# A change to a kernel

A Trainium2 kernel in raw Bass. Each change is traced through the code before it is run; then its result is given, and at the end why.

## The inputs

From the reference program:

~~~python
D_MODEL = 1024
BATCH = 1
SEQ = 256
DEPTH = 2
RMS_EPS = 1e-6
L2_EPS = 1e-6
NEG_INF = -1e30
DN_HEADS = 4
DN_HEAD_DIM = 128
DN_WIDTH = DN_HEADS * DN_HEAD_DIM
DN_CONV = 4
DN_CHUNK = 64
SC_GROUPS = 4
SC_WIDTH = SC_GROUPS * 128
SC_CONV = 3
SWA_Q_HEADS = 16
SWA_KV_HEADS = 2
SWA_HEAD_DIM = 64
SWA_WINDOW = 128
SWA_BLOCK = 128
FFN_DIM = 3584
N_EXPERTS = 8
TOP_K = 2
EXPERT_DIM = 3584
EVEN_IN_SIZES = (DN_WIDTH, DN_WIDTH, DN_WIDTH,
                 DN_WIDTH,
                 DN_HEADS, DN_HEADS,
                 SC_WIDTH, SC_WIDTH, SC_WIDTH)
EVEN_IN = sum(EVEN_IN_SIZES)
EVEN_MIX = DN_WIDTH + SC_WIDTH
ODD_IN_SIZES = (SWA_Q_HEADS * SWA_HEAD_DIM, SWA_KV_HEADS * SWA_HEAD_DIM, SWA_KV_HEADS * SWA_HEAD_DIM)
ODD_IN = sum(ODD_IN_SIZES)
ODD_MIX = SWA_Q_HEADS * SWA_HEAD_DIM
kernel_name = "hybrid_deltanet_shortconv_swa_moe"
_drawn_inputs = setup_inputs
def setup_inputs(seed: int = 0) -> dict:
    key = jax.random.key(seed)
    ks = iter(jax.random.split(key, 32))
    f32 = jnp.float32
    ne = (DEPTH + 1) // 2
    no = DEPTH // 2
    def dense(shape, fan_in):
        return jax.random.normal(next(ks), shape, f32) * (fan_in ** -0.5)
    def gain(shape):
        return 1.0 + 0.05 * jax.random.normal(next(ks), shape, f32)
    x = jax.random.normal(next(ks), (BATCH, SEQ, D_MODEL), f32)
    a_init = jax.random.uniform(next(ks), (ne, DN_HEADS), f32, 1.0, 16.0)
    dt = jnp.exp(jax.random.uniform(next(ks), (ne, DN_HEADS), f32,
                                    float(np.log(1e-3)), float(np.log(1e-1))))
    return {
        "x": x,
        "ev_norm1": gain((ne, D_MODEL)),
        "ev_w_in": dense((ne, D_MODEL, EVEN_IN), D_MODEL),
        "ev_conv_qkv": dense((ne, DN_CONV, 3 * DN_WIDTH), DN_CONV),
        "ev_a_log": jnp.log(a_init),
        "ev_dt_bias": dt + jnp.log(-jnp.expm1(-dt)),
        "ev_o_norm": gain((ne, DN_HEAD_DIM)),
        "ev_conv_sc": dense((ne, SC_CONV, SC_WIDTH), SC_CONV),
        "ev_w_out": dense((ne, EVEN_MIX, D_MODEL), EVEN_MIX),
        "ev_norm2": gain((ne, D_MODEL)),
        "ev_ffn_w1": dense((ne, D_MODEL, FFN_DIM), D_MODEL),
        "ev_ffn_w3": dense((ne, D_MODEL, FFN_DIM), D_MODEL),
        "ev_ffn_w2": dense((ne, FFN_DIM, D_MODEL), FFN_DIM),
        "od_norm1": gain((no, D_MODEL)),
        "od_w_in": dense((no, D_MODEL, ODD_IN), D_MODEL),
        "od_q_norm": gain((no, SWA_HEAD_DIM)),
        "od_k_norm": gain((no, SWA_HEAD_DIM)),
        "od_sinks": 0.5 * jax.random.normal(next(ks), (no, SWA_Q_HEADS), f32),
        "od_w_out": dense((no, ODD_MIX, D_MODEL), ODD_MIX),
        "od_norm2": gain((no, D_MODEL)),
        "od_router": dense((no, D_MODEL, N_EXPERTS), D_MODEL),
        "od_moe_w1": dense((no, N_EXPERTS, D_MODEL, EXPERT_DIM), D_MODEL),
        "od_moe_w3": dense((no, N_EXPERTS, D_MODEL, EXPERT_DIM), D_MODEL),
        "od_moe_w2": dense((no, N_EXPERTS, EXPERT_DIM, D_MODEL), EXPERT_DIM),
    }
def setup_inputs(seed=0):
    import zlib
    import numpy as np
    out = dict(_drawn_inputs(seed))
    spreads = {}
    factors = {'od_q_norm': 2.837, 'od_k_norm': 2.747, 'od_sinks': 16.594}
    for name, (base, spread) in spreads.items():
        noise = np.random.default_rng([zlib.crc32(name.encode()), seed]).standard_normal(out[name].shape)
        drawn = base * np.exp(spread * noise) if base else spread * noise
        out[name] = __import__('jax').numpy.asarray(drawn.astype(out[name].dtype))
    for name, factor in factors.items():
        out[name] = (out[name] * factor).astype(out[name].dtype)
    return out
~~~

## The kernel

This version passes the check below. Parts that the changes do not touch are left out, as marked.

~~~python
from contextlib import ExitStack
import numpy as np
import concourse.bass as bass
from concourse import mybir
F32 = mybir.dt.float32
F32R = mybir.dt.float32r
I32 = mybir.dt.int32
ALU = mybir.AluOpType
ACT = mybir.ActivationFunctionType
AX = mybir.AxisListType
P = 128
D = 1024
T = 256
TT = T // P
KD = D // P
H = 4
GW = 512
F = 3584
NF = F // GW
FC = GW // P
NE = 8
CAP = P
QH, KVH, HD = 16, 2, 64
GRP = QH // KVH
UNIT = KD * GW
HALF = UNIT // 2
NS = 3
EPS = 1e-6
NEG = -1e30
LEVELS = 7
U_Q, U_K, U_V, U_CG, U_XIN, U_BG, U_Z, U_OUT0, U_FFN = 0, 1, 2, 3, 4, 5, 6, 7, 9
# ... lines 32 to 34 left out
U_MOE = U_ROUTER + 1
U_PASS = 3 * NF * NE
EVEN_COL = {U_Q: 0, U_K: 512, U_V: 1024, U_Z: 1536, U_BG: 2056, U_CG: 2568, U_XIN: 3080}
C_ID, C_UI, C_US, C_ONE, C_IOTA, C_MAIN = 0, 128, 256, 384, 512, 640
# ... lines 39 to 57 left out
def band(t, k, n):
    return t[:, 0:k * n].rearrange("p (k n) -> p k n", k=k)
def build_program(nc, a, out, upto=4, dbg=None):
    with ExitStack() as ctx:
        def sb(name, shape, dt=F32):
            return ctx.enter_context(nc.sbuf_tensor(name, shape, dt))
        def sem(names):
            return [ctx.enter_context(nc.semaphore(n)) for n in names.split()]
        raw = [sb(f"raw{s}", [P, UNIT]) for s in range(NS)]
# ... lines 67 to 78 left out
        ident, upper, strict, ones, iota = (cst[:, c:c + P] for c in (C_ID, C_UI, C_US, C_ONE, C_IOTA))
        def view(t, at, *shape):
            v = t[:, at:at + int(np.prod(shape))]
            if len(shape) == 1:
                return v
            names = "abcd"[:len(shape)]
            return v.rearrange(f"p ({' '.join(names)}) -> p {' '.join(names)}",
                               **{k: s for k, s in zip(names[1:], shape[1:])})
        def ar(at, *shape):
            return view(arena, at, *shape)
        def sm(at, *shape):
            return view(small, at, *shape)
        def over_heads(x, n=H):
            return x.unsqueeze(1).to_broadcast([P, n, x.shape[1]])
        def along(x, n):
            return x.unsqueeze(2).to_broadcast([P, x.shape[1], n])
        xn = ar(0, TT, D)
# ... lines 96 to 117 stand in the diff
        kT = ar(5120, KVH, T)
        masks = ar(5632, 2, P)
        hsq = ar(5888, TT, QH + KVH, HD)
        prob = [ar(5888 + 1024 * n, 1024) for n in range(2)]
# ... lines 122 to 133 left out
        beta, gdec, Gc = sm(24, TT, H), sm(32, TT, H), sm(40, TT, H)
        pre, ey, eb, t4, t5, t6 = (sm(48 + 8 * n, TT, H) for n in range(6))
        kd, kg = sm(96, H), sm(100, H)
        alog, dtb, onorm = sm(104, H), sm(108, H), sm(112, 1)
# ... lines 138 to 143 left out
        ps = [ctx.enter_context(nc.psum_tensor(f"ps{n}", [P, GW], F32)) for n in range(8)]
        H1, H3, TP, Y = ps[0:2], ps[2:4], ps[4:6], ps[6:8]
        def heads(t):
            return t[:, :].rearrange("p (h i) -> p h i", i=P)
        def pairs(t):
            return t[:, :].rearrange("p (k t) -> p k t", k=2)
        raw_full = sem("raw_full0 raw_full1 raw_full2")
        hi_ready, lo_ready, unit_used = sem("hi_ready lo_ready unit_used")
        dve_step, act_step = sem("dve_step act_step")
        x_in, cst_in, par_in, wab_in, lev_in, gain_in, x_again, mask_in = sem(
            "x_in cst_in par_in wab_in lev_in gain_in x_again mask_in")
        n_sq, n_ms, n_rt, xn_ready, hT_ps, hThi_ready, hT_ready = sem(
            "n_sq n_ms n_rt xn_ready hT_ps hThi_ready hT_ready")
        out_ps, out_added = sem("out_ps out_added")
        sil_ready, a_ready, aT_ps, aThi_ready, aTlo_ready, y_done, y_added = sem(
            "sil_ready a_ready aT_ps aThi_ready aTlo_ready y_done y_added")
        steps = {"dve": 0, "act": 0}
        def linker(eng, name, s):
            def link(ins):
                steps[name] += 1
                ins.then_inc(s, 1)
                eng.wait_ge(s, steps[name])
            return link
        def load(sp, u, s, dst, src):
            if not (isinstance(u, int) and u < NS):
                sp.wait_ge(lo_ready, 2 * (u - NS + 1))
            sp.dma_start(dst, src).then_inc(raw_full[s], 16)
# ... lines 171 to 177 left out
        def split_lo(dve, u, s, size=UNIT, halves=(0, 1)):
            for h in halves:
                part = slice(h * size // 2, (h + 1) * size // 2)
                dve.wait_ge(hi_ready, 2 * u + h + 1)
                dve.tensor_tensor(wlo[s][:, part], raw[s][:, part], whi[s][:, part].bitcast(F32),
                                  ALU.subtract).then_inc(lo_ready, 1)
        def hi_u(act, u, size=UNIT):
            split_hi(act, u, u % NS, u // NS, size)
        def lo_u(dve, u, size=UNIT):
            split_lo(dve, u, u % NS, size)
# ... lines 188 to 191 left out
        def tokens_by_columns(pe, u, to, tile, n=GW, s=None, left=None, fresh=None):
# ... lines 193 to 202 left out
        def act_norm(act, n, src, between=()):
# ... lines 204 to 214 left out
        def dve_norm(dve, n, link, before=(), between=()):
# ... lines 216 to 228 left out
        def dve_transposed(dve, n0):
            for b in range(4):
                dve.wait_ge(hThi_ready, n0 + b + 1)
                dve.tensor_tensor(hTlo[:, 2 * b:2 * b + 2, :], pairs(ps[b]),
                                  hThi[:, 2 * b:2 * b + 2, :].bitcast(F32), ALU.subtract).then_inc(hT_ready, 1)
# ... lines 234 to 253 left out
        w1f, w3f = (a[n][0].rearrange("(k p) n -> p k n", p=P) for n in ("ev_ffn_w1", "ev_ffn_w3"))
# ... lines 255 to 257 left out
        def ffn_col(w):
            return lambda i: w[:, :, bass.ds(i * GW, GW)]
        def moe_col(w, e):
            return lambda i: w[bass.ds(e, 1), :, :, bass.ds(i * GW, GW)].rearrange("e p k n -> p (e k) n")
# ... lines 262 to 271 stand in the diff
            with sp.Fori(2, NF) as i:
                load(sp, u0 + 3 * i - 1, 2, band(raw[2], KD, GW), w1(i))
                load(sp, u0 + 3 * i, 0, band(raw[0], KD, GW), w3(i))
                load(sp, u0 + 3 * i + 1, 1, band(raw[1], FC, D), w2(i - 1))
            load(sp, u0 + 3 * NF - 1, 2, band(raw[2], FC, D), w2(NF - 1))
        def act_silu(act, tiles, u, g):
# ... lines 278 to 280 left out
            for t in range(tiles):
                act.activation(sil[:, t, :], H1[t][:, :], ACT.Silu).then_inc(sil_ready, 1)
        def act_aT(act, tiles, g):
            for t in range(tiles):
                act.wait_ge(aT_ps, g + t + 1)
                act.copy(aThi[:, t], TP[t][:, :].rearrange("p (c i) -> p c i", c=FC)).then_inc(aThi_ready, 1)
# ... lines 287 to 291 left out
        def dve_aT(dve, tiles, g):
            for t in range(tiles):
                dve.wait_ge(aThi_ready, g + t + 1)
                dve.tensor_tensor(aTlo[:, t], TP[t][:, :].rearrange("p (c i) -> p c i", c=FC),
                                  aThi[:, t].bitcast(F32), ALU.subtract).then_inc(aTlo_ready, 1)
        def pe_up(pe, u, s, to, tiles, left=None, fresh=None):
# ... lines 298 to 313 left out
        (pads, wab_hi, wab_lo, ab_done, proj_taken, gates_in, gates_exp, g_ready, gc_ps,
         conv_done, silu_done, l2_sq, l2_ps, l2_ms, l2_rt, l2_done, row_ready, row_ps, eG_ready,
         diff_ready, dec_exp, nat_ps, nat_ready, kk_ps, kk_taken, qdec_ready, tri_init, aoff_ready,
         m1_ps, m1_ready, upd_ps, T_ready, B_ready, u_ps, u_ready, s1_ps, s1_ready, ws_ps, vnew_ready,
         o_ps, o_sq, o_ssq, o_ms, o_rt, mix_ready, mix_hi, mix_lo) = sem(
            "pads wab_hi wab_lo ab_done proj_taken gates_in gates_exp g_ready gc_ps "
            "conv_done silu_done l2_sq l2_ps l2_ms l2_rt l2_done row_ready row_ps eG_ready "
# ... lines 321 to 337 stand in the diff
                act.dma_start(gain, a["ev_norm1"].to_broadcast([P, D])).then_inc(gain_in, 16)
                act.dma_start(wab.rearrange("p (k n) -> p k n", k=KD),
                              column_block(a["ev_w_in"][0], 4 * GW, 2 * H)).then_inc(wab_in, 16)
                act.dma_start(small[:, 104:320], a["params"]).then_inc(par_in, 16)
                act_norm(act, 0, (x_in, 16))
                act.wait_ge(wab_in, 16)
                act.copy(wabhi[:, :], wab).then_inc(wab_hi, 1)
                for u in (U_Q, U_K, U_V):
                    hi_u(act, u)
                act.wait_ge(xn_ready, 2)
                act.dma_start(lev, a["consts"][:, C_LEV:C_MASK].rearrange("p (n i) -> p n i", i=P)).then_inc(lev_in, 16)
# ... lines 349 to 355 stand in the diff
                act.activation(alog, alog, ACT.Exp).then_inc(gates_exp, 1)
                act.wait_ge(pads, 1)
                for n in range(3):
                    take(n, conv_in[n][:, :, 3:3 + T])
# ... lines 360 to 410 stand in the diff
                    act.copy(hThi[:, 4 * n:4 * n + 4, :], x).then_inc(mix_hi, 1)
                act.dma_start(gain, a["ev_norm2"].to_broadcast([P, D])).then_inc(gain_in, 16)
                for u in (U_FFN, U_FFN + 1):
                    hi_u(act, u)
            @block.vector
            def _(dve):
# ... lines 417 to 422 left out
                dve.tensor_tensor(wablo[:, :], wab, wabhi[:, :].bitcast(F32), ALU.subtract).then_inc(wab_lo, 1)
                lo_u(dve, U_Q)
                dve.wait_ge(ab_done, 1)
                dve.tensor_copy(ab_chan, ps[1][0:2 * H, 0:T]).then_inc(ab_rows, 1)
# ... lines 427 to 446 left out
                link(dve.scalar_tensor_tensor(gdec, t6, -1.0, over_heads(alog, TT), ALU.mult, ALU.mult))
                link(dve.tensor_scalar(eb, eb, 1.0, None, ALU.add))
                dve.reciprocal(beta, eb).then_inc(g_ready, 1)
                dve.wait_ge(gc_ps, 1)
# ... lines 451 to 456 stand in the diff
                    steps["dve"] += H
                    dve.wait_ge(dve_step, steps["dve"])
                    for j in range(1, taps):
                        for c in range(H):
                            ins = dve.scalar_tensor_tensor(dst[:, c, :], src[:, c, j:j + T], w[:, c, j:j + 1],
                                                           dst[:, c, :], ALU.mult, ALU.add)
                            if j < taps - 1:
                                ins.then_inc(dve_step, 1)
                        if j < taps - 1:
                            steps["dve"] += H
                            dve.wait_ge(dve_step, steps["dve"])
                    return ins
                for n, x in enumerate((Q, K, V)):
                    dve.wait_ge(proj_taken, 2 * n + 2)
                    conv(x, conv_in[n], convw[:, H * n:H * n + H], 4).then_inc(conv_done, 1)
                    if n < 2:
                        lo_u(dve, U_XIN + n)
                dve.wait_ge(proj_taken, 8)
                dve.wait_ge(unit_used, 5)
                for b in range(2):
# ... lines 477 to 562 stand in the diff
                                      ALU.subtract).then_inc(mix_lo, 1)
                lo_u(dve, U_FFN)
                dve.wait_ge(x_again, 16)
                for n in range(4):
# ... lines 567 to 569 left out
                    dve.wait_ge((out_ps, unit_used)[t], (h + 1, U_OUT0 + h + 1)[t])
                    x = xres[:, t, h * GW:h * GW + GW]
                    dve.tensor_tensor(x, x, ps[n][:, :], ALU.add).then_inc(out_added, 1)
            @block.tensor
            def _(pe):
# ... lines 575 to 579 left out
                for k in range(KD):
                    ins = product(pe, ps[1][0:2 * H, 0:T], wh[:, k], wl[:, k], hThi[:, k, :], hTlo[:, k, :],
                                  k == 0, k == KD - 1)
                ins.then_inc(ab_done, 1)
# ... lines 584 to 599 stand in the diff
                    ins = pe.transpose(ps[0][:, t * 2 * H:(t + 1) * 2 * H], ab_chan[:, t * P:t * P + P],
                                       ident[0:2 * H, 0:2 * H])
                ins.then_inc(ab_done, 1)
                project(1)
                pe.wait_ge(g_ready, 1)
# ... lines 605 to 688 stand in the diff
                    for t in range(TT):
                        ins = tokens_by_columns(pe, u, ps[2 * h + t][:, :], t)
                        ins.then_inc((out_ps, unit_used)[t], 1)
        if upto >= 2:
          with nc.Block() as block:
            u0, n0 = U_FFN, U_FFN // NS
# ... lines 695 to 704 left out
            def _(act):
                act_norm(act, 1, (out_added, 4))
                act_silu(act, TT, u0, 0)
                with act.Fori(1, NF) as i:
                    w1, w3, w2 = unit_of(i)
# ... lines 710 to 721 left out
            def _(dve):
# ... lines 723 to 737 left out
                def step(i, last):
                    w1, w3, w2 = unit_of(i)
# ... lines 740 to 759 left out
            def _(pe):
# ... lines 761 to 773 left out
                def step(i):
                    w1, w3, w2 = unit_of(i)
# ... lines 776 to 788 left out
        if upto >= 3:
# ... lines 790 to 792 left out
          with nc.Block() as block:
# ... lines 794 to 799 left out
            def _(act):
# ... lines 801 to 823 left out
                for j in range(8):
# ... lines 825 to 827 left out
                    for h in range(4):
                        hh = 4 * g + h
                        at = place(h) * keys
# ... lines 831 to 927 left out
            def _(pe):
# ... lines 929 to 948 left out
                def scores(j):
# ... lines 950 to 952 left out
                    for h in range(4):
                        hh = 4 * g + h
                        rows = slice(HD * (hh % 2), HD * (hh % 2) + HD)
                        keys = P * (1 + t)
                        at = (h // 2) * keys
# ... lines 958 to 969 left out
                def values(j):
# ... lines 971 to 974 left out
                    for h in range(4):
                        hh = 4 * g + h
                        to = ps[6 + hh // 8][:, (hh % 8) * HD:(hh % 8) * HD + HD]
# ... lines 978 to 1011 left out
        if upto >= 4:
          GATHER = [H1[1], H3[1]]
          SCATTER = [H1[1], H3[1], H1[1], H3[1]]
# ... lines 1015 to 1019 left out
          with nc.Block() as block:
            out_t = out[0].rearrange("(t p) d -> p t d", p=P)
            def units(q, e, i):
                u0 = U_MOE + U_PASS * q + 3 * NF * e
# ... lines 1024 to 1068 left out
            def _(act):
# ... lines 1070 to 1080 left out
                def step(q, e, i, before_w3=None, before_aT=None, split_w1=True):
                    n0 = uses(q, e)
                    w1, w3, w2 = units(q, e, i)
# ... lines 1084 to 1122 left out
            def _(dve):
# ... lines 1124 to 1202 left out
                def step(q, e, i, first=None, scat=None, after_gate=None):
                    w1, w3, w2 = units(q, e, i)
# ... lines 1205 to 1231 left out
                def moe(q):
                    n0 = NE * q
# ... lines 1234 to 1254 left out
            def _(pe):
# ... lines 1256 to 1294 left out
                def scatter(n, part):
# ... lines 1296 to 1298 left out
                    for j in part:
# ... lines 1300 to 1302 left out
                        to = SCATTER[j][:, :]
# ... lines 1304 to 1353 left out
    row = lambda v: np.broadcast_to(np.asarray(v).reshape(1, -1), (P, np.asarray(v).size))
# ... lines 1355 to 1372 left out
~~~

## The check

Each version is built for the chip and then run in the instruction-level simulator with its race detector on. The run must end, and the outputs must be finite and agree with the reference within bounds. A version can fail by a data race, a semaphore race, a deadlock, NaN or inf, wrong values, a read of memory that it has not written, or a refusal by the build. The simulator fills memory that was never written with NaN and refuses most reads of bytes that still belong to an earlier tile.

## Change 1, to the kernel above

~~~diff
--- before.py
+++ after.py
@@ -96,22 +96,24 @@
         gain = ar(2048, D)
         Q, K, V = ar(0, H, T), ar(1024, H, T), ar(2048, H, T)
         conv_in = [ar(3072 + H * (3 + T) * n, H, 3 + T) for n in range(3)]
-        l2 = ar(3072, 2, GW)
+        sq = [ar(6180, H, T), ar(3072, H, T)]
         KN = ar(3072, 2, H, P)
         Vn = ar(4096, TT, H, P)
-        attnT = ar(5120, TT, H, P)
+        attnT = view(raw[0], 0, TT, H, P)
+        Achunk = view(raw[0], TT * GW, TT, H, P)
         zs = ar(6180, H, T)
         ysc = ar(7204, H, T)
         cgx = ar(8228, H, 2 + T)
-        Achunk = [ar(2048, H, P), ar(2560, H, P)]
-        Tm, Bm = ar(8228, H, P), ar(8740, H, P)
-        Aoff, M1 = ar(9252, H, P), ar(9764, H, P)
         osq = ar(8228, 2, GW)
         S1 = ar(1024, H, P)
         wT = ar(1536, H, P)
         lev = xres[:, 0, 0:LEVELS * P].rearrange("p (n i) -> p n i", i=P)
         rowbuf = [xres[:, 1, n * GW:(n + 1) * GW].rearrange("p (h i) -> p h i", h=H) for n in range(2)]
-        eG = rowbuf[1]
+        Tm, Bm = (ar(8228, H, P), ar(2048, H, P)), (ar(8740, H, P), ar(2560, H, P))
+        Aoff, M1 = (ar(9252, H, P), ar(5120, H, P)), (ar(9764, H, P), rowbuf[0])
+        eG = ar(5632, H, P)
+        rr = sm(320, 2, TT, H)
+        bk, so, so2, om, orr = (sm(336 + 8 * n, TT, H) for n in range(5))
         qkv = ar(0, TT, D + 2 * KVH * HD)
         qT = ar(2560, KD, T)
         kdup = ar(4608, TT, KVH, 2, HD)
@@ -262,10 +264,11 @@
         ffn_down = lambda i: w2f[bass.ds(i, 1)].rearrange("b p c n -> p (b c) n")
         def moe_down(e):
             return lambda i: w2m[bass.ds(e * NF + i, 1)].rearrange("b p c n -> p (b c) n")
-        def first_loads(sp, u0, w1, w3):
-            load(sp, u0, 0, band(raw[0], KD, GW), w1(0))
-            load(sp, u0 + 1, 1, band(raw[1], KD, GW), w3(0))
-            load(sp, u0 + 2, 2, band(raw[2], KD, GW), w1(1))
+        def first_loads(sp, u0, w1, w3, order=(0, 1, 2)):
+            for n in order:
+                load(sp, u0 + n, n, band(raw[n], KD, GW), (w1(0), w3(0), w1(1))[n])
+                if order[0] and n == 2:
+                    sp.wait_ge(o_ps, 2)
         def swiglu_loads(sp, u0, w1, w3, w2):
             load(sp, u0 + 3, 0, band(raw[0], KD, GW), w3(1))
             load(sp, u0 + 4, 1, band(raw[1], FC, D), w2(0))
@@ -321,17 +324,22 @@
             "diff_ready dec_exp nat_ps nat_ready kk_ps kk_taken qdec_ready tri_init aoff_ready "
             "m1_ps m1_ready upd_ps T_ready B_ready u_ps u_ready s1_ps s1_ready ws_ps vnew_ready "
             "o_ps o_sq o_ssq o_ms o_rt mix_ready mix_hi mix_lo")
-        PROJ = [ps[4:6], ps[6:8]]
+        PROJ = [ps[4:6], ps[6:8], ps[0:2]]
+        O = [ps[4], ps[6]]
         ab_chan = ar(9400 + KD * 2 * H, T)[0:2 * H]
         ab_rows, = sem("ab_rows")
+        BANKS = [0, 1, 0, 1, 0, 1, 2]
         PAIR = [slice(0, 2), slice(2, 4)]
+        NAT = [4, 5, 2, 3]
+        BLOCKS = [(t, b) for t in range(TT) for b in range(2)]
+        brow_taken, = sem("brow_taken")
         with nc.Block() as block:
             @block.sync
             def _(sp):
                 sp.dma_start(xres[:, :, :], a["x"][0].rearrange("(t p) d -> p t d", p=P)).then_inc(x_in, 16)
                 for u in range(U_FFN):
                     load(sp, u, u % NS, *even_unit(u))
-                first_loads(sp, U_FFN, ffn_col(w1f), ffn_col(w3f))
+                first_loads(sp, U_FFN, ffn_col(w1f), ffn_col(w3f), order=(1, 2, 0))
             @block.scalar
             def _(act):
                 act.dma_start(cst[:, :], a["consts"][:, 0:C_MAIN]).then_inc(cst_in, 16)
@@ -349,7 +357,7 @@
                 def take(n, dst):
                     act.wait_ge(unit_used, n + 1)
                     for b in range(2):
-                        act.copy(dst[:, PAIR[b], :], pairs(PROJ[n % 2][b])).then_inc(proj_taken, 1)
+                        act.copy(dst[:, PAIR[b], :], pairs(PROJ[BANKS[n]][b])).then_inc(proj_taken, 1)
                 act.wait_ge(gates_in, 1)
                 act.activation(ey, ey, ACT.Exp).then_inc(gates_exp, 1)
                 act.activation(eb, eb, ACT.Exp).then_inc(gates_exp, 1)
@@ -360,51 +368,46 @@
                     hi_u(act, U_CG + n)
                 take(3, cgx[:, :, 2:2 + T])
                 hi_u(act, U_Z)
-                for n, x in enumerate((Q, K, V)):
+                for n, x in enumerate((Q, K)):
                     act.wait_ge(conv_done, n + 1)
                     act.activation(x, x, ACT.Silu).then_inc(silu_done, 1)
+                for n, x in enumerate((Q, K)):
+                    act.wait_ge(silu_done, n + 1)
+                    act.activation(sq[n], x, ACT.Square).then_inc(l2_sq, 1)
+                act.wait_ge(conv_done, 3)
+                act.activation(V, V, ACT.Silu).then_inc(silu_done, 1)
+                for t in range(TT):
+                    act.wait_ge(diff_ready, t + 1)
+                    act.activation(attnT[:, t], attnT[:, t], ACT.Exp).then_inc(dec_exp, 1)
+                act.activation(kd, kd, ACT.Exp).then_inc(dec_exp, 1)
+                act.activation(kg, Gc[:, 1, :], ACT.Exp).then_inc(dec_exp, 1)
+                act.wait_ge(l2_ms, 1)
+                act.activation(rr, rr, ACT.Sqrt).then_inc(l2_rt, 1)
+                act.activation(eG, heads(ps[3]), ACT.Exp).then_inc(eG_ready, 1)
+                for u in (U_OUT0, U_OUT0 + 1):
+                    hi_u(act, u)
                 act.wait_ge(unit_used, 7)
                 for b in range(2):
-                    act.activation(zs[:, PAIR[b], :], pairs(PROJ[0][b]), ACT.Silu).then_inc(proj_taken, 1)
-                for n, x in enumerate((Q, K)):
-                    act.wait_ge(silu_done, n + 1)
-                    if n:
-                        act.wait_ge(l2_done, 1)
-                    act.activation(l2.rearrange("p a b -> p (a b)"), x.rearrange("p h t -> p (h t)"),
-                                   ACT.Square).then_inc(l2_sq, 1)
-                    act.wait_ge(l2_ms, n + 1)
-                    act.activation(l2, l2, ACT.Sqrt).then_inc(l2_rt, 1)
-                for t in range(TT):
-                    act.wait_ge(diff_ready, t + 1)
-                    act.activation(attnT[:, t], attnT[:, t], ACT.Exp).then_inc(dec_exp, 1)
-                    if t == 0:
-                        act.activation(kd, kd, ACT.Exp).then_inc(dec_exp, 1)
-                        act.activation(kg, Gc[:, 1, :], ACT.Exp).then_inc(dec_exp, 1)
-                act.wait_ge(row_ps, 4)
-                act.activation(eG, heads(ps[1]), ACT.Exp).then_inc(eG_ready, 1)
-                for u in (U_OUT0, U_OUT0 + 1):
-                    hi_u(act, u)
-                for t in range(TT):
-                    for n in range(LEVELS):
-                        for b in range(2):
-                            act.wait_ge(m1_ps, 2 * (LEVELS * t + n) + b + 1)
-                            act.copy(M1[:, PAIR[b]], heads(ps[b])[:, 0:2]).then_inc(m1_ready, 1)
-                    if t == 0:
-                        act.wait_ge(u_ps, 1)
-                        act.copy(Vn[:, 0], heads(ps[6])).then_inc(u_ready, 1)
-                        act.wait_ge(s1_ps, 1)
-                        act.copy(S1, heads(ps[7])).then_inc(s1_ready, 1)
+                    act.activation(zs[:, PAIR[b], :], pairs(PROJ[2][b]), ACT.Silu).then_inc(proj_taken, 1)
+                for t, b in BLOCKS:
+                    act.wait_ge(tri_init, 2 * t + b + 1)
+                    act.copy(Tm[t][:, PAIR[b]], heads(ps[4 + 2 * t + b])[:, PAIR[0]]).then_inc(T_ready, 1)
+                for n in range(1, LEVELS):
+                    for t, b in BLOCKS:
+                        act.wait_ge(m1_ps, 4 * (n - 1) + 2 * t + b + 1)
+                        act.copy(M1[t][:, PAIR[b]], heads(ps[2 * t + b])[:, PAIR[0]]).then_inc(m1_ready, 1)
+                act.wait_ge(u_ps, 1)
+                act.copy(Vn[:, 0], heads(ps[0])).then_inc(u_ready, 1)
                 act.wait_ge(u_ps, 3)
-                act.copy(wT, heads(ps[7])).then_inc(u_ready, 1)
-                act.copy(Vn[:, 1], heads(ps[6])).then_inc(u_ready, 1)
+                act.copy(wT, heads(ps[2])).then_inc(u_ready, 1)
+                act.wait_ge(s1_ps, 1)
+                act.copy(S1, heads(ps[3])).then_inc(s1_ready, 1)
                 for t in range(TT):
                     act.wait_ge(o_ps, t + 1)
-                    act.activation(osq[:, t, :], ps[2 + t][:, :], ACT.Square).then_inc(o_sq, 1)
-                act.wait_ge(o_ms, 2)
-                act.activation(osq, osq, ACT.Sqrt).then_inc(o_rt, 1)
-                act.wait_ge(eG_ready, 1)
-                act.wait_ge(qdec_ready, 1)
-                act.wait_ge(aoff_ready, 4 * LEVELS)
+                    act.activation(osq[:, t, :], O[t][:, :], ACT.Square).then_inc(o_sq, 1)
+                    act.wait_ge(o_ms, t + 1)
+                    act.activation(om[:, t, :], om[:, t, :], ACT.Sqrt).then_inc(o_rt, 1)
+                act.wait_ge(row_ps, 6)
                 act.dma_start(xres[:, :, :], a["x"][0].rearrange("(t p) d -> p t d", p=P)).then_inc(x_again, 16)
                 act.wait_ge(mix_ready, 2)
                 for n, x in enumerate((Q, ysc)):
@@ -451,6 +454,10 @@
                 dve.wait_ge(g_ready, 1)
                 link(dve.tensor_copy(Gc, ps[0][:, 32:32 + 2 * H].rearrange("p (t n) -> p t n", t=TT)))
                 lo_u(dve, U_CG)
+                def row(n, src, tri):
+                    dve.tensor_tensor(rowbuf[n % 2], over_heads(tri), along(src, P), ALU.mult).then_inc(row_ready, 1)
+                for t in range(TT):
+                    row(t, gdec[:, t, :], upper)
                 def conv(dst, src, w, taps):
                     for c in range(H):
                         dve.tensor_scalar(dst[:, c, :], src[:, c, 0:T], w[:, c, 0:1], None, ALU.mult).then_inc(dve_step, 1)
@@ -477,86 +484,104 @@
                     x = cgx[:, PAIR[b], 2:2 + T]
                     dve.tensor_tensor(x, x, pairs(PROJ[0][b]), ALU.mult).then_inc(proj_taken, 1)
                 lo_u(dve, U_Z)
+                dve.wait_ge(lo_ready, 2 * U_Z + 2)
+                for t in range(TT):
+                    dve.wait_ge(row_ps, t + 1)
+                    link(dve.tensor_tensor(attnT[:, t], heads(ps[2 + t]), along(Gc[:, t, :], P), ALU.subtract))
+                    if t == 0:
+                        link(dve.tensor_tensor(kd, heads(ps[2])[:, :, P - 1], Gc[:, 0, :], ALU.subtract))
+                    dve.tensor_scalar(attnT[:, t], attnT[:, t], 0.0, None, ALU.min).then_inc(diff_ready, 1)
+                dve.wait_ge(l2_ps, 1)
+                dve.tensor_scalar(rr, ps[0][:, 64:64 + 4 * H].rearrange("p (a t h) -> p a t h", a=2, t=TT), EPS, None,
+                                  ALU.add).then_inc(l2_ms, 1)
                 dve.wait_ge(proj_taken, 10)
                 link(conv(ysc, cgx, scw, 3))
+                dve.wait_ge(l2_rt, 1)
+                link(dve.reciprocal(rr, rr))
+                rq, rk = rr[:, 0], rr[:, 1]
+                link(dve.tensor_tensor(bk, beta, rk, ALU.mult))
+                for t in range(TT):
+                    row(t, bk[:, t, :], ident)
+                dve.wait_ge(dec_exp, 4)
+                link(dve.tensor_tensor(kg, kg, beta[:, 1, :], ALU.mult))
+                link(dve.tensor_tensor(kg, kg, rk[:, 1, :], ALU.mult))
+                link(dve.tensor_tensor(kd, kd, rk[:, 0, :], ALU.mult))
+                link(dve.tensor_scalar(so, rq, float(P) ** -0.5, None, ALU.mult))
+                link(dve.tensor_tensor(so2, so, so, ALU.mult))
+                link(dve.tensor_scalar(so2, so2, 1.0 / P, None, ALU.mult))
+                for t in range(TT):
+                    link(dve.tensor_tensor(attnT[:, t], attnT[:, t], over_heads(upper), ALU.mult))
+                    link(dve.tensor_tensor(attnT[:, t], attnT[:, t], along(rk[:, t, :], P), ALU.mult))
+                    dve.tensor_tensor(Achunk[:, t], attnT[:, t], over_heads(strict), ALU.mult).then_inc(dve_step, 1)
+                    steps["dve"] += 1
                 dve.wait_ge(unit_used, 6)
                 for b in range(2):
                     x = ysc[:, PAIR[b], :]
                     dve.tensor_tensor(x, x, pairs(PROJ[1][b]), ALU.mult).then_inc(proj_taken, 1)
-                for n, x in enumerate((Q, K)):
-                    dve.wait_ge(l2_ps, 2 * n + 2)
-                    for b in range(2):
-                        ins = dve.tensor_scalar(l2[:, b, :], ps[2 * n + b][:, :], EPS, None, ALU.add)
-                    ins.then_inc(l2_ms, 1)
-                    dve.wait_ge(l2_rt, n + 1)
-                    link(dve.reciprocal(l2, l2))
-                    dve.scalar_tensor_tensor(x.rearrange("p h t -> p (h t)"), x.rearrange("p h t -> p (h t)"),
-                                             float(P) ** -0.5 if n == 0 else 1.0,
-                                             l2.rearrange("p a b -> p (a b)"), ALU.mult, ALU.mult).then_inc(l2_done, 1)
-                for n in range(4):
-                    src, tri = ((gdec, upper), (beta, ident))[n // 2]
-                    if n >= 2:
-                        dve.wait_ge(row_ps, n - 1)
-                    dve.tensor_tensor(rowbuf[n % 2], over_heads(tri), along(src[:, n % 2, :], P),
-                                      ALU.mult).then_inc(row_ready, 1)
-                for t in range(TT):
-                    dve.wait_ge(row_ps, t + 1)
-                    link(dve.tensor_tensor(attnT[:, t], heads(ps[t]), along(Gc[:, t, :], P), ALU.subtract))
-                    if t == 0:
-                        link(dve.tensor_tensor(kd, heads(ps[0])[:, :, P - 1], Gc[:, 0, :], ALU.subtract))
-                    dve.tensor_scalar(attnT[:, t], attnT[:, t], 0.0, None, ALU.min).then_inc(diff_ready, 1)
-                dve.wait_ge(dec_exp, 3)
-                link(dve.tensor_tensor(kg, kg, beta[:, 1, :], ALU.mult))
+                for t in range(TT):
+                    dve.wait_ge(row_ps, 3 + t)
+                    dve.tensor_tensor(Achunk[:, t], heads(ps[t]), Achunk[:, t], ALU.mult).then_inc(brow_taken, 1)
                 for n, (dst, scale) in enumerate(((KN[:, 0], kd), (KN[:, 1], kg), (Vn[:, 0], beta[:, 0, :]),
                                                   (Vn[:, 1], beta[:, 1, :]))):
                     dve.wait_ge(nat_ps, n + 1)
-                    dve.tensor_tensor(dst, heads(ps[4 + n]), along(scale, P), ALU.mult).then_inc(nat_ready, 1)
-                dve.wait_ge(row_ps, 4)
-                for t in range(TT):
-                    dve.wait_ge(dec_exp, 1 if t == 0 else 4)
-                    link(dve.tensor_tensor(attnT[:, t], attnT[:, t], over_heads(upper), ALU.mult))
+                    dve.tensor_tensor(dst, heads(ps[NAT[n]]), along(scale, P), ALU.mult).then_inc(nat_ready, 1)
+                dve.wait_ge(brow_taken, 2)
+                dve.wait_ge(lev_in, 16)
+                def off(n, t, b):
+                    return dve.tensor_tensor(Aoff[t][:, PAIR[b]], Achunk[:, t, PAIR[b]], over_heads(lev[:, n], 2),
+                                             ALU.mult)
+                for t in range(TT):
+                    dve.wait_ge(kk_ps, 2 * t + 1)
+                    link(dve.tensor_tensor(Achunk[:, t], heads(ps[NAT[2 * t]]), Achunk[:, t], ALU.mult))
+                    for b in range(2):
+                        link(off(0, t, b))
+                        dve.tensor_tensor(Bm[t][:, PAIR[b]], over_heads(ident, 2), Aoff[t][:, PAIR[b]],
+                                          ALU.subtract).then_inc(B_ready, 1)
+                for t in range(TT):
                     dve.wait_ge(kk_ps, 2 * t + 2)
-                    link(dve.tensor_tensor(Achunk[t], heads(ps[4 + 2 * t]), attnT[:, t], ALU.mult))
-                    link(dve.tensor_tensor(Achunk[t], heads(ps[2 + t]), Achunk[t], ALU.mult))
-                    link(dve.tensor_tensor(Achunk[t], Achunk[t], over_heads(strict), ALU.mult))
-                    dve.tensor_tensor(attnT[:, t], heads(ps[5 + 2 * t]), attnT[:, t], ALU.mult).then_inc(kk_taken, 1)
+                    dve.tensor_tensor(attnT[:, t], heads(ps[NAT[2 * t + 1]]), attnT[:, t], ALU.mult).then_inc(kk_taken, 1)
+                for t, b in BLOCKS:
+                    dve.wait_ge(B_ready, 2 * t + b + 1)
+                    off(1, t, b).then_inc(aoff_ready, 1)
                 dve.wait_ge(eG_ready, 1)
                 dve.tensor_tensor(Q[:, :, P:T], Q[:, :, P:T], eG, ALU.mult).then_inc(qdec_ready, 1)
-                for u in (U_OUT0, U_OUT0 + 1):
-                    lo_u(dve, u)
-                dve.wait_ge(lev_in, 16)
-                for t in range(TT):
-                    if t:
-                        dve.wait_ge(u_ps, 1)
-                    dve.tensor_copy(Tm, over_heads(ident)).then_inc(T_ready, 2)
-                    dve.tensor_copy(Bm, over_heads(ident)).then_inc(B_ready, 2)
-                    for n in range(LEVELS):
-                        j = LEVELS * t + n
-                        for b in range(2):
-                            if j:
-                                dve.wait_ge(m1_ps, 2 * (j - 1) + b + 1)
-                            dve.tensor_tensor(Aoff[:, PAIR[b]], Achunk[t][:, PAIR[b]], over_heads(lev[:, n], 2),
-                                              ALU.mult).then_inc(aoff_ready, 1)
-                        for b in range(2):
-                            dve.wait_ge(upd_ps, 2 * j + b + 1)
-                            dve.wait_ge(T_ready, 2 * (j + t) + b + 1 if n else 2 * (j + t) + 2)
-                            dve.tensor_tensor(Tm[:, PAIR[b]], Tm[:, PAIR[b]], heads(ps[2 + b])[:, 0:2],
+                for n in range(1, LEVELS):
+                    if n < LEVELS - 1:
+                        for t, b in BLOCKS:
+                            dve.wait_ge(m1_ps, 4 * (n - 1) + 2 * t + b + 1)
+                            off(n + 1, t, b).then_inc(aoff_ready, 1)
+                    if 2 <= n <= 5:
+                        u = U_OUT0 + n // 4
+                        split_lo(dve, u, u % NS, halves=(n % 2,))
+                    for t, b in BLOCKS:
+                        j = 4 * (n - 1) + 2 * t + b
+                        dve.wait_ge(upd_ps, j + 1)
+                        if n < LEVELS - 1:
+                            dve.wait_ge(T_ready, j + 1)
+                            dve.tensor_tensor(Tm[t][:, PAIR[b]], Tm[t][:, PAIR[b]], heads(ps[4 + 2 * t + b])[:, PAIR[0]],
                                               ALU.subtract).then_inc(T_ready, 1)
-                            dve.wait_ge(B_ready, 2 * (j + t) + b + 1 if n else 2 * (j + t) + 2)
-                            dve.tensor_tensor(Bm[:, PAIR[b]], Bm[:, PAIR[b]], heads(ps[4 + b])[:, 0:2],
-                                              ALU.subtract).then_inc(B_ready, 1)
+                        dve.wait_ge(B_ready, j + 1)
+                        dve.tensor_tensor(Bm[t][:, PAIR[b]], Bm[t][:, PAIR[b]], heads(ps[4 + 2 * t + b])[:, PAIR[1]],
+                                          ALU.subtract).then_inc(B_ready, 1)
+                dve.wait_ge(u_ps, 2)
+                link(dve.tensor_copy(Vn[:, 1], heads(ps[1])))
                 dve.wait_ge(ws_ps, 1)
-                dve.wait_ge(u_ready, 3)
-                dve.tensor_tensor(Vn[:, 1], Vn[:, 1], heads(ps[0]), ALU.subtract).then_inc(vnew_ready, 1)
+                dve.tensor_tensor(Vn[:, 1], Vn[:, 1], heads(ps[5]), ALU.subtract).then_inc(vnew_ready, 1)
+                dve.wait_ge(proj_taken, 14)
                 for t in range(TT):
                     dve.wait_ge(o_ssq, t + 1)
-                    dve.tensor_scalar(osq[:, t, :], ps[4 + t][:, :], 1.0 / P, EPS, ALU.mult, ALU.add).then_inc(o_ms, 1)
-                dve.wait_ge(o_rt, 1)
-                link(dve.reciprocal(osq, osq))
-                for t in range(TT):
-                    link(dve.tensor_tensor(osq[:, t, :], osq[:, t, :], ps[2 + t][:, :], ALU.mult))
-                    dve.scalar_tensor_tensor(Q[:, :, t * P:t * P + P], osq[:, t, :].rearrange("p (h i) -> p h i", h=H),
-                                             onorm, zs[:, :, t * P:t * P + P], ALU.mult, ALU.mult).then_inc(mix_ready, 1)
+                    link(dve.tensor_tensor(om[:, t, :], ps[7][:, t * H:t * H + H], so2[:, t, :], ALU.mult))
+                    dve.tensor_scalar(om[:, t, :], om[:, t, :], EPS, None, ALU.add).then_inc(o_ms, 1)
+                    x = Q[:, :, t * P:t * P + P]
+                    link(dve.scalar_tensor_tensor(x, heads(O[t]), onorm, zs[:, :, t * P:t * P + P], ALU.mult, ALU.mult))
+                    dve.wait_ge(o_rt, t + 1)
+                    link(dve.reciprocal(orr[:, t, :], om[:, t, :]))
+                    link(dve.tensor_tensor(orr[:, t, :], orr[:, t, :], so[:, t, :], ALU.mult))
+                    row(t, orr[:, t, :], ident)
+                for t in range(TT):
+                    dve.wait_ge(row_ps, 5 + t)
+                    x = Q[:, :, t * P:t * P + P]
+                    dve.tensor_tensor(x, x, heads(ps[t]), ALU.mult).then_inc(mix_ready, 1)
                 for n, x in enumerate((Q, ysc)):
                     dve.wait_ge(mix_hi, n + 1)
                     dve.tensor_tensor(hTlo[:, 4 * n:4 * n + 4, :], x, hThi[:, 4 * n:4 * n + 4, :].bitcast(F32),
@@ -584,16 +609,21 @@
                 def project(n):
                     u = n
                     if n >= 2:
-                        pe.wait_ge(proj_taken, 2 * (n - 1))
+                        pe.wait_ge(proj_taken, 2 * (n - 1) if n < U_Z else 2 * n)
                     wh, wl = band(whi[u % NS], KD, GW), band(wlo[u % NS], KD, GW)
                     pe.wait_ge(lo_ready, 2 * u + 2)
                     for c in range(H):
                         ch = slice(c * P, c * P + P)
-                        to = pairs(PROJ[n % 2][c // 2])[:, c % 2, :]
+                        to = pairs(PROJ[BANKS[n]][c // 2])[:, c % 2, :]
                         for k in range(KD):
                             ins = product(pe, to, wh[:, k, ch], wl[:, k, ch], hThi[:, k, :], hTlo[:, k, :],
                                           k == 0, k == KD - 1)
                     ins.then_inc(unit_used, 1)
+                def rows(n0, bank):
+                    for n in range(TT):
+                        pe.wait_ge(row_ready, n0 + n + 1)
+                        pe.matmul(ps[bank + n][:, :], ones, rowbuf[n].rearrange("p h i -> p (h i)"), start=True,
+                                  stop=True).then_inc(row_ps, 1)
                 project(0)
                 pe.wait_ge(ab_rows, 1)
                 for t in range(TT):
@@ -605,84 +635,99 @@
                 for t in range(TT):
                     ins = pe.matmul(ps[0][:, 32 + t * H:32 + t * H + H], upper, gdec[:, t, :], start=True, stop=True)
                 ins.then_inc(gc_ps, 1)
-                for n in range(2, 7):
+                for n in range(2, 5):
                     project(n)
+                    if n == 3:
+                        rows(0, 2)
                 for n in range(2):
                     pe.wait_ge(l2_sq, n + 1)
-                    for b in range(2):
-                        pe.matmul(ps[2 * n + b][:, :], ones, l2[:, b, :], start=True, stop=True).then_inc(l2_ps, 1)
-                pe.wait_ge(l2_done, 2)
-                for n in range(4):
-                    pe.wait_ge(row_ready, n + 1)
-                    pe.matmul(ps[n][:, :], ones, rowbuf[n % 2].rearrange("p h i -> p (h i)"), start=True,
-                              stop=True).then_inc(row_ps, 1)
-                pe.wait_ge(proj_taken, 14)
+                    for t in range(TT):
+                        for h in range(H):
+                            at = 64 + (n * TT + t) * H + h
+                            ins = pe.matmul(ps[0][:, at:at + 1], sq[n][:, h, t * P:t * P + P], ones[:, 0:1],
+                                            start=True, stop=True)
+                ins.then_inc(l2_ps, 1)
+                project(5)
+                pe.wait_ge(proj_taken, 10)
+                pe.wait_ge(eG_ready, 1)
                 pe.wait_ge(silu_done, 3)
                 for n in range(4):
                     t = n % 2
                     for h in range(H):
-                        ins = pe.transpose(heads(ps[4 + n])[:, h, :], (K, V)[n // 2][:, h, t * P:t * P + P], ident)
+                        ins = pe.transpose(heads(ps[NAT[n]])[:, h, :], (K, V)[n // 2][:, h, t * P:t * P + P], ident)
                     ins.then_inc(nat_ps, 1)
-                pe.wait_ge(nat_ready, 4)
+                rows(2, 0)
                 for n in range(4):
+                    pe.wait_ge(nat_ready, n + 1)
                     t = n // 2
                     tok = slice(t * P, t * P + P)
                     for h in range(H):
-                        ins = pe.matmul(heads(ps[4 + n])[:, h, :], K[:, h, tok], (K, Q)[n % 2][:, h, tok],
+                        ins = pe.matmul(heads(ps[NAT[n]])[:, h, :], K[:, h, tok], (K, Q)[n % 2][:, h, tok],
                                         start=True, stop=True)
                     ins.then_inc(kk_ps, 1)
+                pe.wait_ge(brow_taken, 2)
+                project(6)
                 pe.wait_ge(kk_taken, 2)
-                pe.wait_ge(eG_ready, 1)
-                for t in range(TT):
-                    for n in range(LEVELS):
-                        j = LEVELS * t + n
-                        for b in range(2):
-                            pe.wait_ge(aoff_ready, 2 * j + b + 1)
-                            pe.wait_ge(T_ready, 2 * (j + t) + 2 + (b if n else 0) - (1 if n else 0))
+                for t, b in BLOCKS:
+                    pe.wait_ge(B_ready, 2 * t + b + 1)
+                    for h in range(2):
+                        ins = pe.transpose(heads(ps[4 + 2 * t + b])[:, h, :], Bm[t][:, 2 * b + h], ident)
+                    ins.then_inc(tri_init, 1)
+                pe.wait_ge(proj_taken, 14)
+                for n in range(1, LEVELS):
+                    for t, b in BLOCKS:
+                        j = 4 * (n - 1) + 2 * t + b
+                        pe.wait_ge(aoff_ready, j + 1)
+                        pe.wait_ge(T_ready, j + 1)
+                        for h in range(2):
+                            ins = pe.matmul(heads(ps[2 * t + b])[:, h, :], Aoff[t][:, 2 * b + h], Tm[t][:, 2 * b + h],
+                                            start=True, stop=True)
+                        ins.then_inc(m1_ps, 1)
+                    for t, b in BLOCKS:
+                        j = 4 * (n - 1) + 2 * t + b
+                        pe.wait_ge(m1_ready, j + 1)
+                        pe.wait_ge(B_ready, j + 1)
+                        if n < LEVELS - 1:
                             for h in range(2):
-                                ins = pe.matmul(heads(ps[b])[:, h, :], Aoff[:, 2 * b + h], Tm[:, 2 * b + h],
-                                                start=True, stop=True)
-                            ins.then_inc(m1_ps, 1)
-                        for b in range(2):
-                            pe.wait_ge(m1_ready, 2 * j + b + 1)
-                            pe.wait_ge(B_ready, 2 * (j + t) + 2 + (b if n else 0) - (1 if n else 0))
-                            for h in range(2):
-                                pe.matmul(heads(ps[2 + b])[:, h, :], Bm[:, 2 * b + h], M1[:, 2 * b + h],
+                                pe.matmul(heads(ps[4 + 2 * t + b])[:, h, :], Bm[t][:, 2 * b + h], M1[t][:, 2 * b + h],
                                           start=True, stop=True)
-                            for h in range(2):
-                                ins = pe.matmul(heads(ps[4 + b])[:, h, :], M1[:, 2 * b + h], Bm[:, 2 * b + h],
-                                                start=True, stop=True)
-                            ins.then_inc(upd_ps, 1)
-                    pe.wait_ge(B_ready, 2 * (LEVELS + 1) * (t + 1))
-                    if t:
-                        pe.wait_ge(s1_ready, 1)
+                        for h in range(2):
+                            ins = pe.matmul(heads(ps[4 + 2 * t + b])[:, 2 + h, :], M1[t][:, 2 * b + h], Bm[t][:, 2 * b + h],
+                                            start=True, stop=True)
+                        ins.then_inc(upd_ps, 1)
+                for t in range(TT):
+                    pe.wait_ge(B_ready, 4 * (LEVELS - 1) + 2 * t + 2)
                     for h in range(H):
-                        ins = pe.matmul(heads(ps[6])[:, h, :], Bm[:, h], Vn[:, t, h], start=True, stop=True)
+                        ins = pe.matmul(heads(ps[t])[:, h, :], Bm[t][:, h], Vn[:, t, h], start=True, stop=True)
                     ins.then_inc(u_ps, 1)
-                    if t == 0:
-                        pe.wait_ge(u_ready, 1)
-                        for h in range(H):
-                            ins = pe.matmul(heads(ps[7])[:, h, :], KN[:, 0, h], Vn[:, 0, h], start=True, stop=True)
-                        ins.then_inc(s1_ps, 1)
                 for h in range(H):
-                    ins = pe.matmul(heads(ps[7])[:, h, :], KN[:, 1, h], Bm[:, h], start=True, stop=True)
+                    ins = pe.matmul(heads(ps[2])[:, h, :], KN[:, 1, h], Bm[1][:, h], start=True, stop=True)
                 ins.then_inc(u_ps, 1)
+                pe.wait_ge(u_ready, 1)
                 for h in range(H):
-                    ins = pe.matmul(heads(ps[2])[:, h, :], Vn[:, 0, h], attnT[:, 0, h], start=True, stop=True)
+                    ins = pe.matmul(heads(ps[3])[:, h, :], KN[:, 0, h], Vn[:, 0, h], start=True, stop=True)
+                ins.then_inc(s1_ps, 1)
+                for h in range(H):
+                    ins = pe.matmul(heads(O[0])[:, h, :], Vn[:, 0, h], attnT[:, 0, h], start=True, stop=True)
                 ins.then_inc(o_ps, 1)
                 pe.wait_ge(u_ready, 2)
+                pe.wait_ge(s1_ready, 1)
                 for h in range(H):
-                    ins = pe.matmul(heads(ps[0])[:, h, :], wT[:, h], S1[:, h], start=True, stop=True)
+                    ins = pe.matmul(heads(ps[5])[:, h, :], wT[:, h], S1[:, h], start=True, stop=True)
                 ins.then_inc(ws_ps, 1)
                 pe.wait_ge(vnew_ready, 1)
                 pe.wait_ge(qdec_ready, 1)
                 for h in range(H):
-                    pe.matmul(heads(ps[3])[:, h, :], S1[:, h], Q[:, h, P:T], start=True, stop=False)
-                    ins = pe.matmul(heads(ps[3])[:, h, :], Vn[:, 1, h], attnT[:, 1, h], start=False, stop=True)
+                    pe.matmul(heads(O[1])[:, h, :], S1[:, h], Q[:, h, P:T], start=True, stop=False)
+                    ins = pe.matmul(heads(O[1])[:, h, :], Vn[:, 1, h], attnT[:, 1, h], start=False, stop=True)
                 ins.then_inc(o_ps, 1)
                 for t in range(TT):
                     pe.wait_ge(o_sq, t + 1)
-                    pe.matmul(ps[4 + t][:, :], ones, osq[:, t, :], start=True, stop=True).then_inc(o_ssq, 1)
+                    for h in range(H):
+                        ins = pe.matmul(ps[7][:, t * H + h:t * H + h + 1], osq[:, t, h * P:h * P + P], ones[:, 0:1],
+                                        start=True, stop=True)
+                    ins.then_inc(o_ssq, 1)
+                rows(4, 0)
                 pe.wait_ge(mix_lo, 2)
                 for h in range(2):
                     u = U_OUT0 + h
~~~

### Trace

1. Diff hunks in order.
 - Buffers: `l2` becomes `sq` (6180, 3072). `attnT` and `Achunk` move into `raw[0]` columns 0..2047. `Tm`, `Bm`, `Aoff`, `M1` become pairs, with `M1[1]` on `rowbuf[0]`. `eG` goes to 5632, and new scalars take `small` 320..375.
 - `first_loads`: gains an order and an `o_ps` wait.
 - Semaphores and banks: `BANKS`, `NAT`, `O`, `BLOCKS`, `brow_taken`. `PROJ` gains `ps[0:2]`.
 - ACT: squares, exponentials, `zs`, T copies and M1 copies are reordered.
 - DVE: rows come early, norms become per-token scalars, and both chunks are inverted together.
 - PE: `rows`, late `project(6)`, transposed T initialisation, new output banks.

2. Does `raw[0]` still hold weights when `attnT` is written? Unit 6 (`U_Z`) is its last even unit. `dve.wait_ge(lo_ready, 2 * U_Z + 2)` is 14, so both halves of unit 6 are split, and each split waited on `hi_ready`. The next load there is unit 9. It follows loads 10 and 11 (`lo_ready` 16 and 18) and `sp.wait_ge(o_ps, 2)`. The last `attnT` read is the matmul that makes `o_ps` 2. Two blocks of 1024 floats fit in 4096. This closes. The default order (0,1,2) skips the wait, since `order[0]` is 0.

3. Arena aliases.
 - `sq[1]` 3072..4096 lies on `conv_in[0]`, dead after `conv_done` 1, which ACT waited for.
 - `sq[0]` is `zs`, written only after `unit_used` 7, later on PE than the l2 matmuls.
 - `eG` 5632..6144 and `Aoff[1]` 5120..5632 lie on `conv_in[2]`. ACT holds `conv_done` 3, and DVE finished that conv.
 - `Tm[1]` and `Bm[1]` cover V. `Bm[1]` is written after `kk_ps` 3, later than V's transposes.
 - `osq` covers `Tm[0]` and `Bm[0]`. `o_ps` 1 follows their PE reads, and matmuls complete in order.
 - The declaration of `small` is left out, so columns 320..375 cannot be sized.

4. Projection banks. Units 0..5 alternate ps4/5 and ps6/7; unit 6 takes ps0/1. `project(5)` waits for `proj_taken` 8, the take of unit 3 from ps6/7. `project(6)` waits for 12 and for `brow_taken` 2, so the DVE reads of ps0/1 are over. DVE adds its two at 8..10 only after waiting for 8, adds 10..12 next, and ACT adds 12..14 after `unit_used` 7. No wait can be met by a mix.

5. Rows. `rows(0, 2)` fills ps2 and ps3 after `row_ready` 1 and 2. DVE reads them after `row_ps` 1 and 2. ACT reads ps3 for `eG` after `l2_ms`, which is later in DVE order, so the two readers do not share the bank at once. PE waits for `eG_ready` before transposing V there. `rows(2, 0)` overwrites ps0's l2 sums only after `row_ready` 3, behind the DVE read into `rr`.

6. Deadlock in the middle section? PE reaches the l2 matmuls after `project(4)`; ACT supplies `l2_sq` 2 before waiting on `diff_ready`. DVE gets `l2_ps`, raises `l2_ms`, and ACT answers with `l2_rt` and `eG_ready`. `hi_u` of units 7 and 8 needs only units 4 and 5 consumed, if `split_hi` (left out) waits for the slot's last use. DVE's `unit_used` 6 comes from `project(5)`, placed before the `eG_ready` wait. No cycle.

7. DVE after `bk`. For t=0 and t=1:
 `dve.tensor_tensor(Achunk[:, t], attnT[:, t], over_heads(strict), ALU.mult).then_inc(dve_step, 1)` followed by `steps["dve"] += 1`. There is no wait here. For t=0, the first `link` of t=1 waits for a higher count and covers it. For t=1, what covers it? Next come `wait_ge(unit_used, 6)`, two `ysc` multiplies, `wait_ge(row_ps, 3)`, the brow multiply of t=0, `wait_ge(row_ps, 4)`, then `dve.tensor_tensor(Achunk[:, t], heads(ps[t]), Achunk[:, t], ...)`, which reads `Achunk[:, 1]`.

8. Could a foreign wait imply completion? `row_ps` 4 comes from PE after `row_ready` 4, raised by `row(1, bk...)` before the Achunk writes. PE before that waits for `proj_taken` 10, `eG_ready` 1 and `silu_done` 3, all satisfiable earlier. `unit_used` 6 needs `proj_taken` 8 and `lo_ready` 12. None depends on the t=1 Achunk write. The first `dve_step` wait above its count is the `link` on the kk multiply, after the brow read. `brow_taken` 2 is also waited for only afterwards. So the read-after-write on `Achunk[:, 1]` has no semaphore edge.

9. Does queue order suffice? The Trainium skill's VectorE page says the drain does not make a same-engine read-after-write safe, though one intervening op removed the stale read on silicon. Three ops intervene here, so values would probably be right. The check has a race detector, however. The kernel guards this dependency at the same distance: in `conv`, three other channel ops lie between writing and reading `dst[:, c, :]`, and `dve.wait_ge(dve_step, steps["dve"])` stands between. The access is unordered by any semaphore.

10. Inversion. Initial B is `I - Aoff`, and T is its PE transpose, matching the old level 0. Level 1, block 0 needs `aoff_ready` 1, `T_ready` 1, `B_ready` 1. Level 3, block 0 has j=8 and needs 9. Level 6, block 3 needs 24 of `aoff_ready` (4+20) and 24 of `T_ready` (4+20). B ends at 28, the count waited before `u` for t=1. ACT raises T to 4 before any DVE T update, because `upd_ps` follows all four first-level `m1`. Bank ps4..7 reuse is held by `B_ready`.

11. Tail. u uses ps0/1, wT ps2, S1 ps3, ws ps5, outputs ps4 and ps6. Both `o_ssq` groups share ps7. The second waits for `o_sq` 2, which ACT raises only after `o_ms` 1, so DVE has left ps7. `row_ps` 6 guards the reload of `xres` against `lev`, `M1[1]` and row reads.

12. Scaling. rk enters through `attnT`, `bk`, `kd` and `kg`; rq enters through `so` and `so2`. `om = ssq * so² / P + eps` agrees with the old normalisation. No value fault.

13. Weighing: only the uncovered `Achunk[:, 1]` dependency remains. It exists on every schedule, though an order-tolerant detector would let it go. The forecast is a data race reported at the second brow multiply.

Verdict before the run: it fails with a data race (chance of passing: 36 in 100).

### Result

The version failed with a data race.

~~~text
RaceCondition: Single-core race (core 0)
READ(raw0) without proper synchronization with prior op WRITE(raw0) which is DVE instruction #138, but this READ is only synchronized with DVE instructions through #137.
Prior Instruction I-483 : DVE TensorTensor wait:S[dve_step]>=84 out=[dt.float32@raw0_set+1536:[[4096, 128], [1, 512]]] in=[dt.float32@raw0_set+512:[[4096, 128], [1, 512]], dt.float32@cst_set+256:[[640, 128], [0, 4], [1, 128]]] op=AluOpType.mult  update:S[dve_step]++1
Current Instruction I-490 : DVE TensorTensor wait:S[row_ps]>=4 out=[dt.float32@raw0_set+1536:[[4096, 128], [1, 512]]] in=[dt.float32@ps1_set:[[512, 128], [1, 512]], dt.float32@raw0_set+1536:[[4096, 128], [1, 512]]] op=AluOpType.mult  update:S[brow_taken]++1
~~~

## Trying a fix

Steps 7 and 8 found this: the second `Achunk` strict multiply is I-483, DVE #138, writing `raw0_set+1536`. The brow multiply I-490 reads it having waited only `row_ps` 4, hence covered through #137. A repair can supply the missing `dve_step` wait, once, before both brow multiplies.

~~~diff
--- before.py
+++ after.py
@@ -519,4 +519,5 @@
                     x = ysc[:, PAIR[b], :]
                     dve.tensor_tensor(x, x, pairs(PROJ[1][b]), ALU.mult).then_inc(proj_taken, 1)
+                dve.wait_ge(dve_step, steps["dve"])
                 for t in range(TT):
                     dve.wait_ge(row_ps, 3 + t)
~~~

Both strict multiplies increment `dve_step` and raise `steps["dve"]`, so the new wait demands exactly the count that the second one brings. It needs no other engine and cannot deadlock. The later `link` calls keep their counts. The remaining risk is a second fault hidden by the first, in the inversion or the tail; the counts there, `B_ready` 28 and `T_ready` 24, agree, so a pass is likely. Chance of passing: 88 in 100.

The patched version passed the check.

The patched version passes, so no other fault shows in the check; it was not run on a chip. The wait cures the fault and gives up no part of the change, though it also orders the t=0 brow multiply after the t=1 strict multiply. Inside the loop it could guard t=1 only. "waited only `row_ps` 4, hence covered through #137" is false: the coverage comes from the earlier `dve_step` wait at 84.

## Why change 1 failed

A same-engine read-after-write on the Vector engine needs a wait that covers the write, or an explicit drain. The message shows the rule, and the Trainium skill's VectorE page agrees that the drain that follows every op by itself does not make such a read safe. Before the change, `link` guarded each of the three `Achunk[t]` multiplies. Harm on a chip is unclear: stale reads were measured between consecutive ops and none after one intervening op, an observation and not a guarantee.

The trace in hindsight. The forecast was right. Steps 7 and 8 decided it.

Step 3 has one slip: "`Aoff[1]` 5120..5632 lie on `conv_in[2]`". Each buffer takes 4 × 259 = 1036 columns, so `conv_in[2]` starts at 5144 and columns 5120..5143 belong to `conv_in[1]`. Both are dead by then, so nothing follows from it. Step 10's "Bank ps4..7 reuse is held by `B_ready`" does not hold for level 1. There ACT's reads of the initial transposes are covered by the `T_ready` waits up to 4, which PE makes before it writes the level 1 updates; `B_ready` 1 to 4 was raised before those transposes. The reuse is still guarded.

The doubt in steps 9 and 13, whether the detector tolerates queue order, is settled: three intervening ops do not satisfy it. Step 3 left the size of `small` open and step 6 rested on the unseen `split_hi`; the patched version passes with both unchanged.

To carry over. Where a raw `then_inc` with a hand-kept count replaces a linked step on the Vector engine, check the last trip of the loop: find the wait that covers its write before the next read of those bytes, and test whether waits on other engines' semaphores really depend on that write.
